# A change to a kernel

A Trainium2 kernel in Tile for eight cores. Each change is traced through the code before it is run; then its result is given, and at the end why.

## The inputs

From the reference program:

~~~python
D_MODEL = 2048
BATCH = 1
SEQ = 512
DEPTH = 1
MEM_LEN = 256
NORM_EPS = 1e-6
DA_HEADS = 8
DA_QK_DIM = 64
DA_V_DIM = 2 * DA_QK_DIM
DA_WIDTH = DA_HEADS * DA_V_DIM
Q_BLOCK = 128
HG_HEADS = 8
HG_DK = 128
HG_DV = 128
HG_WIDTH = HG_HEADS * HG_DV
HG_CHUNK = 64
MIX_WIDTH = DA_WIDTH + HG_WIDTH
DA_Q_COLS = DA_HEADS * 2 * DA_QK_DIM
DA_K_COLS = DA_HEADS * 2 * DA_QK_DIM
DA_V_COLS = DA_WIDTH
HG_KEY_COLS = HG_HEADS * HG_DK
HG_VAL_COLS = HG_HEADS * HG_DV
IN_SIZES = (DA_Q_COLS, DA_K_COLS, DA_V_COLS, HG_KEY_COLS, HG_KEY_COLS, HG_VAL_COLS, HG_VAL_COLS)
IN_COLS = sum(IN_SIZES)
IN_SPLITS = tuple(int(v) for v in np.cumsum(IN_SIZES)[:-1])
REL_BUCKETS = 32
REL_MAX_DIST = 128
CX_HEADS = 4
CX_HEAD_DIM = 128
CX_WIDTH = CX_HEADS * CX_HEAD_DIM
FFN_HIDDEN = ((8 * D_MODEL // 3 + 255) // 256) * 256
kernel_name = "hymba_style_diffattn_hgrn2_hybrid"
~~~

The reference program's inputs, by name, type and shape, before any split over the cores:

~~~text
x: bfloat16 [1, 512, 2048]
mem: bfloat16 [1, 256, 2048]
w_in: bfloat16 [1, 2048, 7168]
w_out: bfloat16 [1, 2048, 2048]
w_cq: bfloat16 [1, 2048, 512]
w_ckv: bfloat16 [1, 2048, 1024]
w_co: bfloat16 [1, 512, 2048]
w_ffn_in: bfloat16 [1, 2048, 11264]
w_ffn_out: bfloat16 [1, 5632, 2048]
mix_pre_g: bfloat16 [1, 2048]
mix_post_g: bfloat16 [1, 2048]
cross_pre_g: bfloat16 [1, 2048]
cross_post_g: bfloat16 [1, 2048]
mem_norm_g: bfloat16 [1, 2048]
ffn_pre_g: bfloat16 [1, 2048]
ffn_post_g: bfloat16 [1, 2048]
da_subln_g: bfloat16 [1, 128]
hg_onorm_g: bfloat16 [1, 128]
lambda_q1: bfloat16 [1, 64]
lambda_k1: bfloat16 [1, 64]
lambda_q2: bfloat16 [1, 64]
lambda_k2: bfloat16 [1, 64]
hg_lb_logits: bfloat16 [1, 1024]
rel_bias: bfloat16 [32, 8]
~~~

## The kernel

This version passes the check below.

~~~python
import numpy as np
import ml_dtypes
from concourse import mybir
import concourse.bass as bass
BF = mybir.dt.bfloat16
F32 = mybir.dt.float32
H16 = mybir.dt.float16
I16 = mybir.dt.int16
A = mybir.AluOpType
F = mybir.ActivationFunctionType
AX = mybir.AxisListType
G8 = [list(range(8))]
ALL = ("core_a", "core_b", "hbm")
NEG = -1.0e30
EPS = 1e-6
SLOT = {3: 0, 4: 1, 0: 2, 1: 3, 2: 4, 5: 5, 6: 6}
BANKS = {"pa": 4, "pm": 2, "pf": 2}
LEVELS = (64, 32, 16, 8, 4, 2, 1)
def input_shard_spec():
    return {
        "w_ckv": (None, None, ALL),
        "w_ffn_out": (None, ALL, None),
    }
def _bucket(d):
    if d < 16:
        return d
    v = 16 + int(np.float32(np.log(np.float32(d) / np.float32(16))) / np.float32(np.log(128 / 16)) * np.float32(16))
    return min(v, 31)
def _consts():
    p = np.arange(128)
    ident = np.eye(128, dtype=np.float32)
    anti = ident[::-1].copy()
    sel = np.zeros((2, 128, 32), np.float32)
    for tl in range(2):
        for q in range(128):
            sel[tl, q, 16 * tl + q % 16] = 1.0
    bfc = np.concatenate([ident, anti, sel[0], sel[1]], axis=1).astype(ml_dtypes.bfloat16)
    hfc = np.concatenate([ident, sel[0], sel[1]], axis=1).astype(np.float16)
    msum = (p[:, None] % 32 == p[None, :] % 32).astype(np.float32) / 2048.0
    msum2 = (p[:, None] % 64 == p[None, :] % 64).astype(np.float32) / 2048.0
    msum16 = (p[:, None] % 16 == p[None, :] % 16).astype(np.float32) / 2048.0
    f32c = np.concatenate([msum2, msum, msum16], axis=1)
    blob = np.concatenate([hfc.view(np.int16), bfc.view(np.int16), f32c.view(np.int16)], axis=1)
    onehot = np.zeros((33, 640), np.float32)
    for y in range(640):
        d = 511 - y
        if d >= 0:
            onehot[_bucket(d), y] = 8.0
        else:
            onehot[32, y] = 1.0
    onehot = onehot.astype(ml_dtypes.bfloat16)
    masks = np.zeros((128, 8, 128), np.int16)
    s = p[:, None]
    t = p[None, :]
    for li, b in enumerate(LEVELS):
        same = (s // (2 * b)) == (t // (2 * b))
        masks[:, li, :] = same & ((s // b) % 2 == 0) & ((t // b) % 2 == 1)
    masks[:, 7, :] = s == t
    return blob, onehot, masks
def kernel(tc, ins, outs):
    nc = tc.nc
    x = ins["x"][0]
    mem = ins["mem"][0]
    w_in = ins["w_in"][0]
    w_out = ins["w_out"][0]
    w_cq = ins["w_cq"][0]
    w_ckv = ins["w_ckv"][0]
    w_co = ins["w_co"][0]
    w_fi = ins["w_ffn_in"][0]
    w_fo = ins["w_ffn_out"][0]
    out = outs[0][0]
    blob, onehot, masks = _consts()
    d_blob = nc.inline_tensor(blob, name="c_blob")
    d_oh = nc.inline_tensor(onehot, name="c_oh")
    d_mask = nc.inline_tensor(masks, name="c_mask")
    d_v = nc.dram_tensor("bias_v", [8, 640], BF)
    d_x2 = nc.dram_tensor("x2_rows", [128, 512], F32)
    pid = nc.sync.partition_id()
    pidg = nc.gpsimd.partition_id()
    with (
        tc.sbuf_pool(name="cst", bufs=1) as cst,
        tc.sbuf_pool(name="wts", bufs=1) as wts,
        tc.sbuf_pool(name="ra", bufs=1) as ra,
        tc.sbuf_pool(name="rb", bufs=1) as rbp,
        tc.sbuf_pool(name="rx", bufs=1) as rx,
        tc.sbuf_pool(name="rw", bufs=1) as rw,
        tc.sbuf_pool(name="rh", bufs=1) as rh,
        tc.sbuf_pool(name="ry", bufs=1) as ry,
        tc.sbuf_pool(name="rz", bufs=1) as rz,
        tc.sbuf_pool(name="act", bufs=1) as act,
        tc.sbuf_pool(name="rot", bufs=2) as rot,
        tc.psum_pool(name="psum", bufs=1) as psp,
        tc.manual_schedule(engines={mybir.EngineType.SP}),
    ):
        def ps(shape, dt=F32, tag="pa"):
            return psp.tile(shape, dt, name=tag, tag=tag, bufs=BANKS[tag])
        nc.scalar.preload_act_table_set("natural_log_exp_and_others")
        epst = cst.tile([128, 1], F32, name="epst")
        nc.vector.memset(epst[:], EPS)
        qz = rh.tile([128, 7, 512], H16, name="qz", offset=0)
        kz = rh.tile([128, 7, 512], H16, name="kz", offset=7168)
        at_in = act.tile([128, 4, 128], H16, name="at_in")
        nc.vector.memset(qz[:], 0.0)
        nc.vector.memset(kz[:], 0.0)
        nc.vector.memset(at_in[:], 0.0)
        xo = rw.tile([128, 1024], BF, name="xo", offset=0)
        xsrc = x[bass.ds(pid * 64, 64), :]
        nc.sync.dma_start(out=xo[:], in_=bass.AP(xsrc.tensor, xsrc.offset, [[1024, 2], [2048, 64], [1, 1024]]))
        mo = rw.tile([128, 512], BF, name="mo", offset=2048)
        msrc = mem[bass.ds(pid * 32, 32), :]
        gmix = cst.tile([16, 128], BF, name="gmix")
        nc.scalar.dma_start(out=gmix[:], in_=ins["mix_pre_g"][0].rearrange("(k p) -> k p", p=128))
        cb = cst.tile([128, 1280], I16, name="cb")
        nc.scalar.dma_start(out=cb[:], in_=d_blob[:])
        chf = cb[:, 0:192].bitcast(H16)
        cbf = cb[:, 192:512].bitcast(BF)
        cf = cb[:, 512:1280].bitcast(F32)
        msum2, msum, msum16 = cf[:, 0:128], cf[:, 128:256], cf[:, 256:384]
        gm4 = cst.tile([4, 512], BF, name="gm4")
        nc.gpsimd.dma_start(out=gm4[:], in_=ins["mem_norm_g"][0].rearrange("(c n) -> c n", c=4))
        g48 = cst.tile([32, 128], BF, name="g48")
        for n, nm in enumerate(("cross_pre_g", "ffn_pre_g")):
            nc.gpsimd.dma_start(out=g48[16 * n : 16 * n + 16, :], in_=ins[nm][0].rearrange("(k p) -> k p", p=128))
        oh = cst.tile([33, 640], BF, name="oh")
        nc.gpsimd.dma_start(out=oh[:], in_=d_oh[:])
        rb = cst.tile([33, 8], BF, name="rb")
        nc.vector.memset(rb[32:33, :], NEG)
        nc.gpsimd.dma_start(out=rb[0:32, :], in_=ins["rel_bias"][:, :])
        lamv = cst.tile([128, 4, 64], BF, name="lamv")
        for n, nm in enumerate(("lambda_q1", "lambda_k1", "lambda_q2", "lambda_k2")):
            nc.gpsimd.dma_start(out=lamv[:, n, :], in_=ins[nm][0:1, :].broadcast_to([128, 64]))
        gv = cst.tile([128, 2, 128], BF, name="gv")
        nc.gpsimd.dma_start(out=gv[:, 0, :], in_=ins["da_subln_g"][0:1, :].broadcast_to([128, 128]))
        nc.gpsimd.dma_start(out=gv[:, 1, :], in_=ins["hg_onorm_g"][0:1, :].broadcast_to([128, 128]))
        ident = cbf[:, 0:128]
        anti = cbf[:, 128:256]
        sel = (cbf[:, 256:288], cbf[:, 288:320])
        ident16 = chf[:, 0:128]
        sel16 = (chf[:, 128:160], chf[:, 160:192])
        win = ra.tile([128, 16, 7, 128], BF, name="win", offset=0)
        wv = w_in.rearrange("(k p) (g c) -> p k g c", p=128, g=7)
        last_win = []
        def sync_dep(inst, on, cls="Sync"):
            tc.add_manual_dep(inst.ins, on.ins.name, mybir.DependencyInfo(getattr(mybir.DependencyClass, cls), mybir.DependencyReason.DATA), reason="order")
        chain = []
        def paced(inst, depth):
            if len(chain) >= depth:
                sync_dep(inst, chain[-depth])
            chain.append(inst)
        def load_win(gs):
            for k in range(0, 16, 4):
                for g in gs:
                    last_win[:] = last_win + [nc.sync.dma_start(out=win[:, k : k + 4, SLOT[g], :], in_=wv[:, k : k + 4, g, bass.ds(pid * 128, 128)])]
        load_win((3, 4))
        nc.sync.dma_start(out=mo[:], in_=bass.AP(msrc.tensor, msrc.offset, [[512, 4], [2048, 32], [1, 512]]))
        def sigmoid(dst, src):
            nc.scalar.activation(dst, src, F.Abs)
            nc.scalar.activation(dst, dst, F.Exp, scale=-1.0)
            nc.scalar.activation(dst, dst, F.Ln, bias=1.0)
            nc.vector.scalar_tensor_tensor(dst, src, 0.0, dst, A.min, A.subtract)
            nc.scalar.activation(dst, dst, F.Exp)
        def rsqrt_cols(dst, src, n, mul=1.0):
            nc.scalar.activation(dst, src, F.Ln, bias=epst[:], scale=mul)
            nc.scalar.activation(dst, dst, F.Exp, scale=-0.5)
        xst = cst.tile([128, 2], F32, name="xst")
        xjk = rw.tile([128, 1024], BF, name="xjk", offset=4096)
        nc.scalar.activation(xjk[:, 0:512], xo[:, 0:512], F.Square, accum_out=xst[:, 0:1])
        nc.vector.scalar_tensor_tensor(xjk[:, 512:1024], xo[:, 512:1024], 1.0, xo[:, 512:1024], A.mult, A.mult, accum_out=xst[:, 1:2])
        rps = ps([128, 1])
        for j in range(2):
            nc.tensor.matmul(rps[:], lhsT=msum2, rhs=xst[:, j : j + 1], start=j == 0, stop=j == 1)
        rx_ = cst.tile([128, 1], F32, name="rx_")
        rsqrt_cols(rx_[:], rps[:], 1)
        gT = cst.tile([128, 4, 16], F32, name="gT")
        gm_ps = ps([128, 16], BF)
        nc.tensor.transpose(gm_ps[:], gmix[:], ident[0:16, 0:16])
        nc.vector.tensor_copy(gT[:, 0, :], gm_ps[:])
        xh = xo[:].bitcast(H16)
        xsend = rw.tile([128, 8, 2, 64], H16, name="xsend", offset=6144)
        xT = [rbp.tile([128, 8, 512], H16, name=f"xT{q}", offset=8192 * q) for q in range(2)]
        for q in range(2):
            nc.vector.tensor_scalar(xh[:, 512 * q : 512 * q + 512], xo[:, 512 * q : 512 * q + 512], rx_[:], None, A.mult)
        for q in range(2):
            tp = ps([128, 4, 2, 64], H16)
            for kk in range(4):
                nc.tensor.transpose(tp[:, kk].rearrange("p c t -> p (c t)"), xh[:, 512 * q + 128 * kk : 512 * q + 128 * kk + 128], ident16)
            gap = gT[:, 0, :].rearrange("p (c k) -> p k c", c=2)[:, 4 * q : 4 * q + 4].unsqueeze(3).broadcast_to([128, 4, 2, 64])
            xready = nc.vector.tensor_mul(xsend[:, 4 * q : 4 * q + 4], tp[:], gap)
        with tc.collective(replica_groups=G8, stream="x", shared_outs=[xT[0][:], xT[1][:]], sems=2) as cc:
            incs = []
            for q in range(2):
                src = xsend[:, 4 * q : 4 * q + 4].rearrange("p k c t -> p (k c t)")
                incs.append(cc.remote_dma_broadcast_einops(xT[q][:], src, remote_sem=cc.sems[q], repeat="R p f -> S p R f"))
            for q in range(2):
                cc.wait_inc(cc.sems[q], incs[q], acquire=[xT[q][:]])
        gT_ps = ps([128, 48], BF)
        gm4v = gm4[:].rearrange("c (p k) -> c k p", k=4)
        for k in range(4):
            nc.tensor.transpose(gT_ps[:, 4 * k : 4 * k + 4], gm4v[:, k], ident[0:4, 0:4])
        nc.tensor.transpose(gT_ps[:, 16:48], g48[:], ident[0:32, 0:32])
        nc.vector.tensor_copy(gT[:, 1, :].rearrange("p (c k) -> p k c", c=4), gT_ps[:, 0:16].rearrange("p (k c) -> p k c", k=4))
        nc.vector.tensor_copy(gT[:, 2:4, :], gT_ps[:, 16:48].rearrange("p (a k) -> p a k", a=2))
        def xk(n):
            q, kk, c = n // 8, (n // 2) % 4, n % 2
            return 8 * c + 4 * q + kk, xT[q][:].rearrange("p R (k c t) -> p k c R t", k=4, c=2)[:, kk, c]
        load_win((0, 1))
        sync_dep(last_win[8], xready)
        vps = ps([8, 512])
        vps2 = ps([8, 128])
        nc.tensor.matmul(vps[:], lhsT=rb[:], rhs=oh[:, 0:512], start=True, stop=True)
        nc.tensor.matmul(vps2[:], lhsT=rb[:], rhs=oh[:, 512:640], start=True, stop=True)
        vsb = cst.tile([8, 640], BF, name="vsb")
        nc.vector.tensor_copy(vsb[:, 0:512], vps[:])
        nc.vector.tensor_copy(vsb[:, 512:640], vps2[:])
        nc.gpsimd.dma_start(out=d_v[:, :], in_=vsb[:])
        tr = cst.tile([128, 512], BF, name="tr")
        row = d_v[bass.ds(pidg, 1), 0:512]
        win_ap = bass.AP(row.tensor, row.offset, [[1, 128], [1, 512]])
        nc.gpsimd.dma_start(out=tr[:], in_=win_ap)
        load_win((2, 5, 6))
        mst = cst.tile([128, 1], F32, name="mst")
        nc.scalar.activation(xjk[:, 0:512], mo[:], F.Square, accum_out=mst[:])
        mps = ps([128, 1])
        nc.tensor.matmul(mps[:], lhsT=msum, rhs=mst[:], start=True, stop=True)
        rm_ = cst.tile([128, 1], F32, name="rm_")
        rsqrt_cols(rm_[:], mps[:], 1)
        mh = mo[:].bitcast(H16)
        nc.vector.tensor_scalar(mh, mo[:], rm_[:], None, A.mult)
        msend = rw.tile([128, 512], H16, name="msend", offset=8192)
        memT = rx.tile([128, 8, 512], H16, name="memT", offset=0)
        tp = ps([128, 4, 4, 32], H16, tag="pm")
        mhv = mh.rearrange("r (p k) -> r k p", k=4)
        for kk in range(4):
            nc.tensor.transpose(tp[:, kk].rearrange("p c t -> p (c t)"), mhv[:, kk], ident16)
        gap = gT[:, 1, :].rearrange("p (c k) -> p k c", c=4).unsqueeze(3).broadcast_to([128, 4, 4, 32])
        nc.vector.tensor_mul(msend[:].rearrange("p (k c t) -> p k c t", k=4, c=4), tp[:], gap)
        with tc.collective(replica_groups=G8, stream="m", shared_outs=[memT[:]], sems=1) as cc:
            inc = cc.remote_dma_broadcast_einops(memT[:], msend[:], remote_sem=cc.sems[0], repeat="R p f -> S p R f")
            mem_trigger = cc.last_trigger
            cc.wait_inc(cc.sems[0], inc, acquire=[memT[:]])
        mask = cst.tile([128, 8, 128], I16, name="mask")
        nc.sync.dma_start(out=mask[:], in_=d_mask[:])
        wckv = wts.tile([128, 16, 128], BF, name="wckv", offset=0)
        nc.sync.dma_start(out=wckv[:].rearrange("p (c k) n -> p c (k n)", c=4), in_=w_ckv.rearrange("(c p k) n -> p c (k n)", c=4, k=4))
        wo = rw.tile([128, 2, 2048], BF, name="wo", offset=16384)
        for b in range(2):
            nc.sync.dma_start(out=wo[:, b, :], in_=w_out[bass.ds(pid * 128 + 1024 * b, 128), :])
        wcq = rw.tile([128, 16, 512], BF, name="wcq", offset=0)
        for k in range(0, 16, 4):
            paced(nc.sync.dma_start(out=wcq[:, k : k + 4, :], in_=w_cq.rearrange("(k p) c -> p k c", p=128)[:, k : k + 4, :]), 3)
        xres = []
        for h in range(2):
            t = act.tile([128, 512], BF, name=f"xres{h}")
            row = x[bass.ds(pid * 16 + 256 * h, 1), :]
            for c in range(4):
                src = bass.AP(row.tensor, row.offset + 512 * c, [[128 * 2048, 2], [2048, 16], [1, 512]])
                nc.sync.dma_start(out=t[32 * c : 32 * c + 32, :], in_=src)
            xres.append(t)
        gpost = {}
        for nm in ("mix_post_g", "cross_post_g", "ffn_post_g"):
            t = cst.tile([128, 512], BF, name=nm)
            g = ins[nm][0:1, :]
            nc.sync.dma_start(out=t[:], in_=bass.AP(g.tensor, g.offset, [[512, 4], [0, 32], [1, 512]]))
            gpost[nm] = t
        qk_mm = {}
        def proj_T(g, R0=0, R1=8):
            p = ps([128, 8, 64], tag="pf")
            for n in range(16):
                k, xv = xk(n)
                mm = nc.tensor.matmul(p[:, R0:R1], lhsT=win[:, k, SLOT[g], :], rhs=xv[:, R0:R1], start=n == 0, stop=n == 15)
            qk_mm[R0 // 4] = mm
            return p[:, R0:R1].rearrange("p R t -> p (R t)")
        pf = proj_T(3)
        az = rh.tile([128, 512], F32, name="az", offset=16384)
        nc.scalar.activation(az[:], pf, F.Abs)
        nc.scalar.activation(az[:], az[:], F.Exp, scale=-1.0)
        nc.scalar.activation(az[:], az[:], F.Ln, bias=1.0)
        lf = rh.tile([128, 512], F32, name="lf", offset=18432)
        lf_op = nc.vector.scalar_tensor_tensor(lf[:], pf, 0.0, az[:], A.min, A.subtract)
        bc = rh.tile([128, 512], F32, name="bc", offset=20480)
        nc.vector.tensor_tensor_scan(bc[:], lf[:], lf[:], 0.0, A.add, A.bypass)
        nc.scalar.activation(az[:], lf[:], F.Exp)
        kh = rh.tile([128, 512], H16, name="kh", offset=22528)
        nc.vector.tensor_scalar(kh[:], az[:], -1.0, 1.0, A.mult, A.add)
        pq = proj_T(4)
        qh = rh.tile([128, 512], H16, name="qh", offset=23552)
        nc.scalar.activation(qh[:], pq, F.Copy)
        lsc = cst.tile([128, 2, 64], F32, name="lsc")
        lsum = cst.tile([128, 2], F32, name="lsum")
        for m in range(2):
            lam_op = nc.vector.scalar_tensor_tensor(lsc[:, m, :], lamv[:, 2 * m, :], 1.0, lamv[:, 2 * m + 1, :], A.mult, A.mult, accum_out=lsum[:, m : m + 1])
            sync_dep(lam_op, lf_op, "NoSync")
        lexp = cst.tile([128, 2], F32, name="lexp")
        nc.scalar.activation(lexp[:], lsum[:], F.Exp)
        nlam = cst.tile([128, 1], F32, name="nlam")
        nc.vector.tensor_sub(nlam[:], lexp[:, 1:2], lexp[:, 0:1])
        nc.vector.tensor_scalar(nlam[:], nlam[:], -0.2, None, A.add)
        gda = cst.tile([128, 128], F32, name="gda")
        lam_op = nc.vector.tensor_scalar(gda[:], gv[:, 0, :], 0.8, None, A.mult)
        ghg = cst.tile([128, 128], F32, name="ghg")
        sync_dep(lam_op, lf_op, "NoSync")
        lam_op = nc.vector.tensor_copy(ghg[:], gv[:, 1, :])
        sync_dep(lam_op, lf_op, "NoSync")
        qd = rh.tile([128, 512], H16, name="qd", offset=24576)
        kd = rh.tile([128, 512], H16, name="kd", offset=25600)
        def qk_half(h):
            for g, dst in ((0, qd), (1, kd)):
                p = proj_T(g, 4 * h, 4 * h + 4)
                nc.scalar.activation(dst[:, 256 * h : 256 * h + 256], p, F.Copy)
        vig = act.tile([128, 4, 384], H16, name="vig")
        sg = act.tile([128, 4, 128], F32, name="sg")
        def proj_tok(i):
            p = ps([128, 384], tag="pf")
            for n in range(16):
                k, xv = xk(n)
                for a in range(2):
                    mm = nc.tensor.matmul(p[64 * a : 64 * a + 64, :], lhsT=xv[:, 2 * i + a], rhs=win[:, k, 4:7, :], start=n == 0, stop=n == 15, skip_group_check=True)
                    behind(mm)
            nc.scalar.activation(vig[:, i, :], p[:], F.Copy)
        pool_ops = []
        def level_ops(b, lo, n, qdst, kdst):
            v = bc[:, lo : lo + 2 * b * n].rearrange("p (n b) -> p n b", b=2 * b)
            if b == 256:
                dd = rh.tile([128, 512], F32, name="ddx", offset=16384)
                ee = rh.tile([128, 512], F32, name="eex", offset=18432)
            else:
                dd = rot.tile([128, 256], F32, name="dd", bufs=2)
                ee = rot.tile([128, 256], F32, name="ee", bufs=2)
            dv = dd[:, 0 : 2 * b * n].rearrange("p (n b) -> p n b", b=2 * b)
            pool_ops.append(nc.gpsimd.tensor_sub(dv, v, v[:, :, b - 1 : b].broadcast_to([128, n, 2 * b])))
            ev = ee[:, 0 : 2 * b * n].rearrange("p (n b) -> p n b", b=2 * b)
            nc.scalar.activation(ev[:, :, 0:b], dv[:, :, 0:b], F.Exp, scale=-1.0)
            nc.scalar.activation(ev[:, :, b : 2 * b], dv[:, :, b : 2 * b], F.Exp)
            qv = qh[:, lo : lo + 2 * b * n].rearrange("p (n b) -> p n b", b=2 * b)
            kv = kh[:, lo : lo + 2 * b * n].rearrange("p (n b) -> p n b", b=2 * b)
            nc.vector.tensor_mul(kdst, kv[:, :, 0:b], ev[:, :, 0:b])
            nc.vector.tensor_mul(qdst, qv[:, :, b : 2 * b], ev[:, :, b : 2 * b])
        kx = act.tile([128, 3, 256], H16, name="kx")
        qx = act.tile([128, 3, 256], H16, name="qx")
        at_x = act.tile([128, 2, 128], H16, name="at_x")
        at_y = act.tile([128, 2, 256], H16, name="at_y")
        def hg_half(h):
            lo = 256 * h
            kd1 = kx[:, h, 0:128].unsqueeze(1)
            qd1 = qx[:, h, 0:128].unsqueeze(1)
            level_ops(128, lo, 1, qd1, kd1)
            for li, b in enumerate(LEVELS):
                n = 128 // b
                qv = qz[:, li, lo : lo + 256].rearrange("p (n b) -> p n b", b=2 * b)
                kv = kz[:, li, lo : lo + 256].rearrange("p (n b) -> p n b", b=2 * b)
                level_ops(b, lo, n, qv[:, :, b : 2 * b], kv[:, :, 0:b])
            px = ps([128, 128])
            behind(nc.tensor.matmul(px[:], lhsT=kx[:, h, 0:128], rhs=qx[:, h, 0:128], start=True, stop=True))
            nc.scalar.activation(at_x[:, h, :], px[:], F.Copy)
            for l2 in range(4):
                pl = ps([128, 2, 2, 128])
                for e in range(2):
                    li = 2 * l2 + e
                    for tl in range(2):
                        t0 = lo + 128 * tl
                        if li < 7:
                            ka, qa = kz[:, li, t0 : t0 + 128], qz[:, li, t0 : t0 + 128]
                        else:
                            ka, qa = kh[:, t0 : t0 + 128], qh[:, t0 : t0 + 128]
                        behind(nc.tensor.matmul(pl[:, e, tl, :], lhsT=ka, rhs=qa, start=True, stop=True, skip_group_check=True))
                for e in range(2):
                    li = 2 * l2 + e
                    nc.vector.copy_predicated(at_in[:, 2 * h : 2 * h + 2, :], mask[:, li, :].unsqueeze(1).broadcast_to([128, 2, 128]), pl[:, e])
        def hg_cross():
            level_ops(256, 0, 1, qx[:, 2, :].unsqueeze(1), kx[:, 2, :].unsqueeze(1))
            py = ps([128, 2, 256])
            for j in range(2):
                nc.tensor.matmul(py[:, j, :], lhsT=kx[:, 2, 128 * j : 128 * j + 128], rhs=qx[:, 2, :], start=True, stop=True, skip_group_check=True)
            nc.scalar.activation(at_y[:], py[:], F.Copy)
        om = [act.tile([128, 256], H16, name=f"om{i}") for i in range(4)]
        ysend = [ry.tile([128, 2048], H16, name=f"ysend{i}", offset=4096 * (i % 2)) for i in range(4)]
        yrecv = [rz.tile([128, 2048], H16, name=f"yrecv{i}", offset=4096 * (i % 2)) for i in range(4)]
        def hg_out(i):
            p = ps([128, 128])
            parts = [(at_in[:, i, :], i)]
            if i % 2 == 1:
                parts.append((at_x[:, i // 2, :], i - 1))
            if i >= 2:
                parts += [(at_y[:, j, 128 * (i - 2) : 128 * (i - 2) + 128], j) for j in range(2)]
            for n, (a, j) in enumerate(parts):
                nc.tensor.matmul(p[:], lhsT=a, rhs=vig[:, j, 128:256], start=n == 0, stop=n == len(parts) - 1)
            th = rot.tile([128, 128], F32, name="th")
            sigmoid(th[:], vig[:, i, 256:384])
            nc.gpsimd.tensor_mul(th[:], th[:], vig[:, i, 256:384])
            nc.gpsimd.tensor_mul(sg[:, i, :], th[:], ghg[:])
            s = rot.tile([128, 1], F32, name="hs")
            junk = rot.tile([128, 128], BF, name="junk")
            nc.scalar.activation(junk[:], p[:], F.Square, accum_out=s[:])
            rsqrt_cols(s[:], s[:], 1, 1.0 / 128)
            nc.vector.scalar_tensor_tensor(om[i][:, 128:256], p[:], s[:], sg[:, i, :], A.mult, A.mult)
        pms = {}
        def da_s(i):
            nk = 128 * (i + 1)
            u0 = 384 - 128 * i
            pm = []
            cs = rot.tile([128, 2], F32, name="cs")
            for m in range(2):
                p = ps([128, 512])
                q = slice(64 * m, 64 * m + 64)
                mm = nc.tensor.matmul(p[:, 0:nk], lhsT=anti, rhs=tr[:, u0:512], start=True, stop=False)
                sync_dep(mm, qk_mm[i // 2], "NoSync")
                behind(mm)
                nc.tensor.matmul(p[:, 0:nk], lhsT=qd[q, 128 * i : 128 * i + 128], rhs=kd[q, 0:nk], start=False, stop=True)
                mx = rot.tile([128, 1], F32, name="mx", bufs=4)
                nc.vector.reduce_max(mx[:], p[:, 0:nk], AX.X)
                nc.vector.tensor_scalar(mx[:], mx[:], -0.125, None, A.mult)
                e = rot.tile([128, 512], H16, name="pe", bufs=4)
                nc.scalar.activation(e[:, 0:nk], p[:, 0:nk], F.Exp, bias=mx[:], scale=0.125, accum_out=cs[:, m : m + 1])
                pm.append(e)
            nc.vector.reciprocal(cs[:], cs[:])
            nc.vector.tensor_mul(cs[:, 1:2], cs[:, 1:2], nlam[:])
            nc.vector.tensor_scalar(pm[1][:, 0:nk], pm[1][:, 0:nk], cs[:, 1:2], None, A.mult)
            nc.vector.scalar_tensor_tensor(pm[0][:, 0:nk], pm[0][:, 0:nk], cs[:, 0:1], pm[1][:, 0:nk], A.mult, A.add)
            pms[i] = pm
        def da_v(i):
            pm = pms[i]
            tp = ps([128, 4, 128], H16)
            for j in range(i + 1):
                nc.tensor.transpose(tp[:, j, :], pm[0][:, 128 * j : 128 * j + 128], ident16)
            aT = rot.tile([128, 4, 128], H16, name="aT")
            nc.vector.tensor_copy(aT[:, 0 : i + 1, :], tp[:, 0 : i + 1, :])
            po = ps([128, 128])
            for j in range(i + 1):
                nc.tensor.matmul(po[:], lhsT=aT[:, j, :], rhs=vig[:, j, 0:128], start=j == 0, stop=j == i)
            s = rot.tile([128, 1], F32, name="ds")
            junk = rot.tile([128, 128], BF, name="junk")
            nc.scalar.activation(junk[:], po[:], F.Square, accum_out=s[:])
            rsqrt_cols(s[:], s[:], 1, 1.0 / 128)
            nc.vector.scalar_tensor_tensor(om[i][:, 0:128], po[:], s[:], gda[:], A.mult, A.mult)
        def evac(n, dst, src):
            if n % 2 == 0:
                nc.vector.tensor_copy(dst, src)
            else:
                nc.scalar.activation(dst, src, F.Copy)
        triggers = []
        def send_rows(dst, src, i):
            with tc.collective(replica_groups=G8, stream=("y", i), shared_outs=[dst[:]], sems=1) as cc:
                inc = cc.remote_dma_broadcast_einops(dst[:], src[:], remote_sem=cc.sems[0], rearrange="R (S r) f -> S (R r) f", sizes={"S": 8, "R": 8})
                triggers.append(cc.last_trigger)
                cc.wait_inc(cc.sems[0], inc, acquire=[dst[:]])
        def out_proj(i):
            tp = ps([128, 2, 128], H16)
            for b in range(2):
                nc.tensor.transpose(tp[:, b, :], om[i][:, 128 * b : 128 * b + 128], ident16)
            oT = rot.tile([128, 2, 128], H16, name="oT")
            nc.vector.tensor_copy(oT[:], tp[:])
            for n in range(4):
                p = ps([128, 512])
                for b in range(2):
                    nc.tensor.matmul(p[:], lhsT=oT[:, b, :], rhs=wo[:, b, 512 * n : 512 * n + 512], start=b == 0, stop=b == 1)
                evac(n, ysend[i][:, 512 * n : 512 * n + 512], p[:])
            send_rows(yrecv[i], ysend[i], i)
        kvall = act.tile([128, 8, 256], H16, name="kvall")
        vmem = act.tile([128, 2, 512], H16, name="vmem")
        def mem_kv():
            mv = memT[:].rearrange("p R (k c t) -> p k c R t", k=4, c=4)
            p = ps([128, 8, 32], tag="pm")
            for k in range(16):
                nc.tensor.matmul(p[:], lhsT=wckv[:, k, :], rhs=mv[:, k % 4, k // 4], start=k == 0, stop=k == 15)
            kvs = act.tile([128, 256], H16, name="kvs")
            nc.scalar.activation(kvs[:], p[:].rearrange("p R t -> p (R t)"), F.Copy)
            with tc.collective(replica_groups=G8, stream="kv", shared_outs=[kvall[:]], sems=1) as cc:
                inc = cc.remote_dma_broadcast_einops(kvall[:], kvs[:], remote_sem=cc.sems[0], repeat="R p f -> S p R f")
                cc.wait_inc(cc.sems[0], inc, acquire=[kvall[:]])
        def mem_v():
            tp = ps([128, 2, 4, 128], H16, tag="pm")
            for mb in range(2):
                for hd in range(4):
                    nc.tensor.transpose(tp[:, mb, hd, :], kvall[:, 4 + hd, 128 * mb : 128 * mb + 128], ident16)
            nc.vector.tensor_copy(vmem[:], tp[:].rearrange("p m h d -> p m (h d)"))
        def row_rstd(src, nm, ms=None):
            s = rot.tile([128, 1], F32, name=nm + "s")
            junk = rot.tile([128, 512], BF, name="junk5", bufs=1)
            nc.scalar.activation(junk[:, 0 : src.shape[-1]], src, F.Square, accum_out=s[:])
            p = ps([128, 1], tag="pm")
            nc.tensor.matmul(p[:], lhsT=msum if ms is None else ms, rhs=s[:], start=True, stop=True)
            r = rot.tile([128, 1], F32, name=nm + "r")
            rsqrt_cols(r[:], p[:], 1)
            return r
        red_mm = []
        def behind(mm):
            if red_mm:
                sync_dep(mm, red_mm[0], "NoSync")
        def reduce_rows(rec, sl, after=None):
            p = ps([128, 512], tag="pm")
            for c in range(4):
                for tl in range(2):
                    mm = nc.tensor.matmul(p[32 * c : 32 * c + 32, :], lhsT=sl[tl], rhs=rec[tl][:, 512 * c : 512 * c + 512], start=tl == 0, stop=tl == 1, skip_group_check=True)
                    if after is not None:
                        sync_dep(mm, after, "NoSync")
            red_mm[:] = [mm]
            return p
        def diag(r, nm):
            d = rot.tile([128, 128], H16, name="diag", bufs=2)
            nc.vector.tensor_scalar(d[:], ident16, r, None, A.mult)
            return d
        def gained(p, gain, dt=F32, nm="yn"):
            y = rot.tile([128, 512], dt, name=nm, bufs=1)
            nc.vector.tensor_mul(y[:], p[:], gain[:])
            return y
        hsend = [act.tile([128, 512], H16, name=f"hsend{h}") for h in range(2)]
        hall = [[rh.tile([128, 8, 256], H16, name=f"hall{h}{q}", offset=8192 * h + 4096 * q) for q in range(2)] for h in range(2)]
        x2s = []
        def middle_steps(h):
            p = reduce_rows(yrecv[2 * h : 2 * h + 2], sel16, ffn_mm.get((0, 0)))
            r0 = row_rstd(p[:], f"x1_{h}")
            y = gained(p, gpost["mix_post_g"], H16, "y16")
            d0 = diag(r0[:], "d0")
            tp = ps([128, 4, 4, 32], tag="pm")
            for kk in range(4):
                dst = tp[:, kk].rearrange("p c t -> p (c t)")
                nc.tensor.matmul(dst, lhsT=xres[h][:, 128 * kk : 128 * kk + 128], rhs=ident, start=True, stop=False, skip_group_check=True)
                nc.tensor.matmul(dst, lhsT=y[:, 128 * kk : 128 * kk + 128], rhs=d0[:], start=False, stop=True, skip_group_check=True)
            h1T = rot.tile([128, 4, 4, 32], H16, name="h1T", bufs=1)
            gap = gT[:, 2, :].rearrange("p (c k) -> p k c", c=4).unsqueeze(3).broadcast_to([128, 4, 4, 32])
            nc.vector.tensor_mul(h1T[:], tp[:], gap)
            x1 = act.tile([128, 512], F32, name=f"x1_{h}")
            nc.vector.scalar_tensor_tensor(x1[:], y[:], r0[:], xres[h][:], A.mult, A.add)
            r1 = row_rstd(x1[:], f"c{h}")
            pq = ps([128, 128], tag="pm")
            for hd in range(4):
                for k in range(16):
                    nc.tensor.matmul(pq[:, 32 * hd : 32 * hd + 32], lhsT=wcq[:, k, 128 * hd : 128 * hd + 128], rhs=h1T[:, k % 4, k // 4, :], start=k == 0, stop=k == 15, skip_group_check=True)
            if h == 0:
                mem_v()
            qx_ = rot.tile([128, 128], H16, name="qxs", bufs=1)
            nc.vector.tensor_copy(qx_[:], pq[:])
            psc = ps([128, 256], tag="pm")
            for hd in range(4):
                nc.tensor.matmul(psc[32 * hd : 32 * hd + 32, :], lhsT=qx_[:, 32 * hd : 32 * hd + 32], rhs=kvall[:, hd, :], start=True, stop=True, skip_group_check=True)
            mx = rot.tile([128, 1], F32, name="cmx")
            nc.vector.reduce_max(mx[:], psc[:], AX.X)
            rs = rot.tile([128, 1], F32, name="crs")
            nc.vector.tensor_scalar(rs[:], r1[:], 128.0 ** -0.5, None, A.mult)
            nc.vector.scalar_tensor_tensor(mx[:], mx[:], -1.0, rs[:], A.mult, A.mult)
            pe = rot.tile([128, 256], H16, name="cpe", bufs=1)
            ss = rot.tile([128, 1], F32, name="css")
            nc.scalar.activation(pe[:], psc[:], F.Exp, bias=mx[:], scale=rs[:], accum_out=ss[:])
            nc.vector.reciprocal(ss[:], ss[:])
            nc.vector.tensor_scalar(pe[:], pe[:], ss[:], None, A.mult)
            tp = ps([128, 2, 128], H16, tag="pm")
            for mb in range(2):
                nc.tensor.transpose(tp[:, mb, :], pe[:, 128 * mb : 128 * mb + 128], ident16)
            pT = rot.tile([128, 2, 128], H16, name="cpT", bufs=1)
            nc.vector.tensor_copy(pT[:], tp[:])
            po = ps([128, 128], tag="pm")
            for hd in range(4):
                for mb in range(2):
                    nc.tensor.matmul(po[:, 32 * hd : 32 * hd + 32], lhsT=vmem[:, mb, 128 * hd : 128 * hd + 128], rhs=pT[:, mb, 32 * hd : 32 * hd + 32], start=mb == 0, stop=mb == 1, skip_group_check=True)
            ox = rot.tile([128, 128], H16, name="cox", bufs=1)
            nc.vector.tensor_copy(ox[:], po[:])
            py = ps([128, 512], tag="pm")
            for hd in range(4):
                for c in range(4):
                    nc.tensor.matmul(py[32 * c : 32 * c + 32, :], lhsT=ox[:, 32 * hd : 32 * hd + 32], rhs=wco[:, hd, 512 * c : 512 * c + 512], start=hd == 0, stop=hd == 3, skip_group_check=True)
            ry_ = row_rstd(py[:], f"x2_{h}")
            y = gained(py, gpost["cross_post_g"])
            x2h = rot.tile([128, 512], H16, name="x2h", bufs=1)
            nc.vector.scalar_tensor_tensor(x2h[:], y[:], ry_[:], x1[:], A.mult, A.add)
            r2 = row_rstd(x2h[:], f"f{h}")
            x2 = rh.tile([128, 512], F32, name=f"x2_{h}", offset=16384 + 2048 * h)
            nc.vector.scalar_tensor_tensor(x2[:], y[:], ry_[:], x1[:], A.mult, A.add)
            x2s.append(x2)
            d2 = diag(r2[:], "d2")
            yield
            with tc.collective(replica_groups=G8, stream=("h", h), shared_outs=[hall[h][0][:], hall[h][1][:]], sems=2) as cc:
                incs = []
                for q in range(2):
                    tp = ps([128, 2, 4, 32], tag="pm")
                    for kk in range(2):
                        c0 = 128 * (2 * q + kk)
                        nc.tensor.matmul(tp[:, kk].rearrange("p c t -> p (c t)"), lhsT=x2h[:, c0 : c0 + 128], rhs=d2[:], start=True, stop=True, skip_group_check=True)
                    gap = gT[:, 3, :].rearrange("p (c k) -> p k c", c=4)[:, 2 * q : 2 * q + 2].unsqueeze(3).broadcast_to([128, 2, 4, 32])
                    piece = hsend[h][:, 256 * q : 256 * q + 256]
                    nc.vector.tensor_mul(piece.rearrange("p (k c t) -> p k c t", k=2, c=4), tp[:], gap)
                    incs.append(cc.remote_dma_broadcast_einops(hall[h][q][:], piece, remote_sem=cc.sems[q], repeat="R p f -> S p R f"))
                for q in range(2):
                    cc.wait_inc(cc.sems[q], incs[q], acquire=[hall[h][q][:]])
        steps = {}
        def middle(h):
            if h not in steps:
                steps[h] = middle_steps(h)
            next(steps[h], None)
        hid = [(ra, wts)[h].tile([128, 6, 256], BF, name=f"hid{h}", offset=(24576, 0)[h]) for h in range(2)]
        zsend = [ry.tile([128, 2048], BF, name=f"zsend{i}", offset=4096 * (i % 2)) for i in range(4)]
        zrecv = [rz.tile([128, 2048], BF, name=f"zrecv{i}", offset=4096 * (i % 2)) for i in range(4)]
        ffn_mm = {}
        def ffn_in(h, js):
            hv = [hall[h][q][:].rearrange("p R (k c T r) -> p k c T R r", k=2, c=4, T=2) for q in range(2)]
            for j in js:
                p = ps([128, 2, 256], tag="pa")
                m = 128 if j < 5 else 64
                for u in range(2 if j < 5 else 1):
                    for n in range(16):
                        kk, c = n // 4, n % 4
                        mm = nc.tensor.matmul(p[:, u, :], lhsT=wfi[u][:, 4 * c + kk, 128 * j : 128 * j + 128], rhs=hv[kk // 2][:, kk % 2, c], start=n == 0, stop=n == 15, skip_group_check=True)
                ffn_mm[h, j] = mm
                gate = p[0:m, 0, :]
                up = p[:, 1, :] if j < 5 else p[64:128, 0, :]
                th = rot.tile([128, 256], F32, name="fth", bufs=2)
                sigmoid(th[0:m, :], gate)
                nc.vector.tensor_mul(th[0:m, :], th[0:m, :], gate)
                nc.vector.tensor_mul(hid[h][0:m, j, :], th[0:m, :], up)
        def ffn_out(h, T):
            i = 2 * h + T
            for n in range(4):
                p = ps([128, 512], tag="pa")
                for j in range(6):
                    m = 128 if j < 5 else 64
                    nc.tensor.matmul(p[:], lhsT=hid[h][0:m, j, 128 * T : 128 * T + 128], rhs=wfo[0:m, j, 512 * n : 512 * n + 512], start=j == 0, stop=j == 5)
                evac(n, zsend[i][:, 512 * n : 512 * n + 512], p[:])
            send_rows(zrecv[i], zsend[i], i)
        fin = [rh.tile([128, 8, 512], BF, name=f"fin{h}", offset=8192 * h) for h in range(1)]
        def finish(h):
            p = reduce_rows(zrecv[2 * h : 2 * h + 2], sel)
            r = row_rstd(p[:], f"z{h}")
            y = gained(p, gpost["ffn_post_g"])
            o = act.tile([128, 512], BF, name=f"x3_{h}")
            nc.vector.scalar_tensor_tensor(o[:], y[:], r[:], x2s[h][:], A.mult, A.add)
            with tc.collective(replica_groups=G8, stream=("f", h), shared_outs=[fin[h][:]], sems=1) as cc:
                inc = cc.remote_dma_broadcast_einops(fin[h][:], o[:], remote_sem=cc.sems[0], repeat="R p f -> S p R f")
                cc.wait_inc(cc.sems[0], inc, acquire=[fin[h][:]])
            for c in range(4):
                for tl in range(2):
                    r0 = 256 * h + 128 * tl
                    dst = out[r0 : r0 + 128, 512 * c : 512 * c + 512].rearrange("(R r) f -> r R f", r=16)
                    eng = nc.sync if (c + tl) % 2 == 0 else nc.scalar
                    eng.dma_start(out=dst, in_=fin[h][32 * c + 16 * tl : 32 * c + 16 * tl + 16, :, :])
        gp8 = cst.tile([128, 256], BF, name="gp8")
        g = ins["ffn_post_g"][0:1, :]
        nc.gpsimd.dma_start(out=gp8[:], in_=bass.AP(g.tensor, g.offset, [[256, 8], [0, 16], [1, 256]]))
        x2p = []
        finT = [rh.tile([128, 8, 256], BF, name=f"finT{T}", offset=8192 + 4096 * T) for T in range(2)]
        def x2_eighths():
            nc.gpsimd.dma_start(out=d_x2[:, :], in_=x2s[1][:])
            for T in range(2):
                x2p.append(rx.tile([128, 256], F32, name=f"x2p{T}", offset=1024 * T))
                for c in range(4):
                    src = bass.AP(d_x2, (32 * c + 16 * T) * 512, [[256, 2], [512, 16], [1, 256]])
                    nc.gpsimd.dma_start(out=x2p[T][32 * c : 32 * c + 32, :], in_=src)
        def finish_tile(T):
            p = ps([128, 256], tag="pm")
            for c in range(4):
                for a in range(2):
                    c0 = 256 * (2 * c + a)
                    nc.tensor.matmul(p[32 * c : 32 * c + 32, :], lhsT=sel[a], rhs=zrecv[2 + T][:, c0 : c0 + 256], start=a == 0, stop=a == 1, skip_group_check=True)
            r = row_rstd(p[:], f"zt{T}", msum16)
            y = rot.tile([128, 256], F32, name="yt", bufs=1)
            nc.vector.tensor_mul(y[:], p[:], gp8[:])
            o = rx.tile([128, 256], BF, name=f"x3t{T}", offset=2048 + 512 * T)
            nc.vector.scalar_tensor_tensor(o[:], y[:], r[:], x2p[T][:], A.mult, A.add)
            with tc.collective(replica_groups=G8, stream=("t", T), shared_outs=[finT[T][:]], sems=1) as cc:
                inc = cc.remote_dma_broadcast_einops(finT[T][:], o[:], remote_sem=cc.sems[0], repeat="R p f -> S p R f")
                cc.wait_inc(cc.sems[0], inc, acquire=[finT[T][:]])
            for c in range(8):
                r0 = 256 + 128 * T
                dst = out[r0 : r0 + 128, 256 * c : 256 * c + 256].rearrange("(R r) f -> r R f", r=16)
                eng = nc.sync if c % 2 == 0 else nc.scalar
                eng.dma_start(out=dst, in_=finT[T][16 * c : 16 * c + 16, :, :])
        def _w(f, n):
            def g(*a):
                with nc.named_scope(n + '_'.join(str(q)[:2] for q in a)):
                    return f(*a)
            return g
        qk_half = _w(qk_half, 'qk_half')
        da_s = _w(da_s, 'da_s')
        da_v = _w(da_v, 'da_v')
        proj_tok = _w(proj_tok, 'proj_tok')
        hg_half = _w(hg_half, 'hg_half')
        hg_cross = _w(hg_cross, 'hg_cross')
        hg_out = _w(hg_out, 'hg_out')
        out_proj = _w(out_proj, 'out_proj')
        mem_kv = _w(mem_kv, 'mem_kv')
        x2_eighths = _w(x2_eighths, 'x2_eighths')
        middle = _w(middle, 'middle')
        finish_tile = _w(finish_tile, 'finish_tile')
        ffn_in = _w(ffn_in, 'ffn_in')
        ffn_out = _w(ffn_out, 'ffn_out')
        finish = _w(finish, 'finish')
        qk_half(0)
        da_s(0)
        da_s(1)
        proj_tok(0)
        hg_half(0)
        proj_tok(1)
        sync_dep(mem_trigger, pool_ops[7], "NoSync")
        da_v(0)
        da_v(1)
        hg_out(0)
        hg_out(1)
        out_proj(0)
        out_proj(1)
        qk_half(1)
        mem_kv()
        wco = rx.tile([128, 4, 2048], BF, name="wco", offset=0)
        for k in range(4):
            ld = nc.sync.dma_start(out=wco[:, k, :], in_=w_co[128 * k : 128 * k + 128, :])
            if k == 0:
                sync_dep(ld, triggers[1])
            paced(ld, 3)
        proj_tok(2)
        hg_cross()
        middle(0)
        proj_tok(3)
        wfg = ra.tile([128, 16, 768], BF, name="wfg", offset=0)
        wfu = rbp.tile([128, 16, 704], BF, name="wfu", offset=0)
        wfi = (wfg, wfu)
        hg_half(1)
        middle(0)
        da_s(2)
        da_s(3)
        da_v(2)
        da_v(3)
        hg_out(2)
        hg_out(3)
        out_proj(2)
        out_proj(3)
        fv = w_fi.rearrange("(k p) c -> p k c", p=128)
        for c0, cn, kn in ((0, 256, 8), (256, 448, 4)):
            for u in range(2):
                for k in range(0, 16, kn):
                    src = fv[:, k : k + kn, bass.ds(pid * 704 + 5632 * u + c0, cn)]
                    paced(nc.sync.dma_start(out=wfi[u][:, k : k + kn, c0 : c0 + cn], in_=src), 3)
        nc.gpsimd.tensor_copy(wfg[:, :, 704:768], wfu[:, :, 640:704])
        ffn_in(0, (0,))
        middle(1)
        middle(1)
        x2_eighths()
        wfo = rw.tile([128, 6, 2048], BF, name="wfo", offset=0)
        for j in range(5):
            paced(nc.sync.dma_start(out=wfo[:, j, :], in_=w_fo[128 * j : 128 * j + 128, :]), 3)
        nc.sync.dma_start(out=wfo[0:64, 5, :], in_=w_fo[640:704, :])
        ffn_in(0, range(1, 6))
        ffn_out(0, 0)
        ffn_out(0, 1)
        finish(0)
        ffn_in(1, range(6))
        ffn_out(1, 0)
        ffn_out(1, 1)
        finish_tile(0)
        finish_tile(1)
~~~

## The check

Each version is built for the chip and then run in the instruction-level simulator with its race detector on. The run must end, and the outputs must be finite and agree with the reference within bounds. A version can fail by a data race, a semaphore race, a deadlock, NaN or inf, wrong values, a read of memory that it has not written, or a refusal by the build. The simulator fills memory that was never written with NaN and refuses most reads of bytes that still belong to an earlier tile. Tile gives a tile its slot at its first write; tiles of one tag take their slots in the order in which the code first writes them, while other ready work may be reordered; a deadlock over slots is found when the kernel is built.

## Change 1, to the kernel above

~~~diff
--- before.py
+++ after.py
@@ -468,10 +468,10 @@
                 inc = cc.remote_dma_broadcast_einops(kvall[:], kvs[:], remote_sem=cc.sems[0], repeat="R p f -> S p R f")
                 cc.wait_inc(cc.sems[0], inc, acquire=[kvall[:]])
         def mem_v():
-            tp = ps([128, 2, 4, 128], H16, tag="pm")
+            tp = ps([128, 2, 4, 128], H16, tag="pf")
             for mb in range(2):
                 for hd in range(4):
-                    nc.tensor.transpose(tp[:, mb, hd, :], kvall[:, 4 + hd, 128 * mb : 128 * mb + 128], ident16)
+                    behind(nc.tensor.transpose(tp[:, mb, hd, :], kvall[:, 4 + hd, 128 * mb : 128 * mb + 128], ident16))
             nc.vector.tensor_copy(vmem[:], tp[:].rearrange("p m h d -> p m (h d)"))
         def row_rstd(src, nm, ms=None):
             s = rot.tile([128, 1], F32, name=nm + "s")
@@ -526,8 +526,6 @@
             for hd in range(4):
                 for k in range(16):
                     nc.tensor.matmul(pq[:, 32 * hd : 32 * hd + 32], lhsT=wcq[:, k, 128 * hd : 128 * hd + 128], rhs=h1T[:, k % 4, k // 4, :], start=k == 0, stop=k == 15, skip_group_check=True)
-            if h == 0:
-                mem_v()
             qx_ = rot.tile([128, 128], H16, name="qxs", bufs=1)
             nc.vector.tensor_copy(qx_[:], pq[:])
             psc = ps([128, 256], tag="pm")
@@ -706,14 +704,15 @@
         proj_tok(2)
         hg_cross()
         middle(0)
+        da_s(2)
+        da_s(3)
+        mem_v()
         proj_tok(3)
         wfg = ra.tile([128, 16, 768], BF, name="wfg", offset=0)
         wfu = rbp.tile([128, 16, 704], BF, name="wfu", offset=0)
         wfi = (wfg, wfu)
         hg_half(1)
         middle(0)
-        da_s(2)
-        da_s(3)
         da_v(2)
         da_v(3)
         hg_out(2)
~~~

### Trace

1. The diff in order.
- Hunk 1, `mem_v`: `tp` moves from tag "pm" (2 banks) to "pf" (2 banks). Each of the eight transposes is wrapped in `behind`. The destination stays `vmem`.
- Hunk 2, `middle_steps`: the `if h == 0: mem_v()` between the `pq` matmuls and `qx_` goes.
- Hunk 3, main sequence: after the first `middle(0)` come `da_s(2)`, `da_s(3)` and `mem_v()`, then `proj_tok(3)`. The two `da_s` calls after the second `middle(0)` go. Tags touched: "pa", "pf", "pe", "cs", "mx".

2. The bank size of the new `tp`: 2·4·128 elements of 2 bytes is 2048 bytes per partition, which is one PSUM bank of 2 KiB as the Trainium skill's PSUM page gives it. The other "pf" users are `proj_T`, at most 8·64·4 = 2048 bytes, and `proj_tok`, 384·4 = 1536 bytes. Tag "pf" keeps the same slot size. The transposes write H16 from H16 input, which is the input dtype, and VectorE reads the tile. This is legal.

3. Can the "pf" slots jam? Before `mem_v` the last "pf" tile is that of `proj_tok(2)`, released by its `vig` copy; the next is that of `proj_tok(3)`. With two slots, `tp` waits at most for an earlier evacuation that does not depend on `mem_v`. No loop of waits is seen on this tag itself.

4. `behind` adds a NoSync edge to `red_mm[0]`, both on TensorE. At the time of `mem_v()`, `red_mm` holds the last matmul of `reduce_rows` from `middle(0)`, traced earlier. The edge points backwards, so it makes no cycle. The same holds for the `behind(mm)` inside the moved `da_s` calls.

5. The moved `da_s(2)` reads `qd[q, 256:384]` and `kd[q, 0:384]`; `da_s(3)` reads `qd[q, 384:512]` and `kd[q, 0:512]`. `qk_half(1)` writes columns 256:512 of both and is issued before `mem_kv()`, so the data exists. `sync_dep(mm, qk_mm[i // 2])` takes `qk_mm[1]`, set by that call. `nlam` and `tr` are early constants.

6. Slots of the moved `da_s`: "pe" has four. `da_s(0)` and `da_s(1)` took all four, and `da_v(0)` and `da_v(1)`, traced before, are their last readers. `da_s(2)` and `da_s(3)` take the four again and hold them until `da_v(2)` and `da_v(3)`. Nothing in `hg_half(1)` or the second `middle(0)` uses "pe". The "cs" tiles have two slots and end within each call. This closes.

7. Who writes `vmem` before its first read? The only writer is `nc.vector.tensor_copy(vmem[:], ...)` in `mem_v`. The only reader is in `middle_steps`: `nc.tensor.matmul(po[:, 32 * hd : 32 * hd + 32], lhsT=vmem[:, mb, 128 * hd : 128 * hd + 128], ...)`.
`middle(0)` creates the generator and runs `next` once, up to the `yield`. That `yield` stands after `d2 = diag(r2[:], "d2")`. On the way come `reduce_rows`, `pq`, `psc`, `pe`, `pT`, `po`, `ox`, `py`, `x2h`. So the eight `po` matmuls (hd 0 to 3, mb 0 and 1) are traced in the first `middle(0)`.

8. Is there an earlier call to `mem_v`? The main sequence has `mem_kv()` after `qk_half(1)`, but it writes only `kvs` and `kvall`. `mem_v` is not wrapped by `_w` and has now one call, after the first `middle(0)`, `da_s(2)` and `da_s(3)`. So the first read of `vmem` precedes its first write in the order of the code. Before the change the call stood ahead of `po`, inside the same step.

9. Can the scheduler put this right by reordering? Dependencies follow the traced accesses: a read before a write becomes write-after-read, so the copy is held behind the `po` matmuls instead of the reverse. `vmem` comes from `act.tile([128, 2, 512], ...)` with one slot and has no memset; a slot is given at the first write, which has not happened when `po` reads it. The first trip, hd = 0, mb = 0, reads `vmem[:, 0, 0:128]` with no content; the last reads `vmem[:, 1, 384:512]` likewise.

10. How does it show? The read takes bytes never written under that name. They are fresh, filled with NaN, or belong to whatever lies there, and the check refuses such a read. Later effects, NaN through `ox`, `py` and `x2h`, would come after. Whether the tracing itself stops at the tile without a slot is not shown by the printed lines.

11. Weighing: tags, banks, edges and `da_s` operands close. The `vmem` read ahead of its writer is certain on every schedule and first meets the check as a read of unwritten memory. A build stop or deadlock over the tile's missing slot is less likely.

Verdict before the run: it reads memory that it has not written, or goes out of bounds (chance of passing: 3 in 100).

### Result

The version read memory that it had not written, or went out of bounds.

~~~text
concourse.bass_interp.WorkerFailure: Worker process crashed during simulation: 1 (exit code 1), 3 (exit code 1), 5 (exit code 1), 6 (exit code 1), 7 (exit code 1), 8 (exit code 1)
Worker 1 raised RuntimeError: Attempt to read data for sbuf tensor vmem_386 (id: 75) accessed memory that's uninitialized
(The other workers' errors are in this exception's `raised`, and on stderr.)
~~~

## Trying a fix

Step 7 found it: worker 1's message names sbuf tensor `vmem_386`, the `vmem` tile that the `po` matmuls read in the first `middle(0)`, ahead of the late `mem_v()`. The call has to be traced before those matmuls, here by moving it ahead of that `middle(0)`; the errors of the other listed workers are not printed.

~~~diff
--- before.py
+++ after.py
@@ -704,8 +704,8 @@
         proj_tok(2)
         hg_cross()
+        mem_v()
         middle(0)
         da_s(2)
         da_s(3)
-        mem_v()
         proj_tok(3)
         wfg = ra.tile([128, 16, 768], BF, name="wfg", offset=0)
~~~

The copy into `vmem` is now traced before its only reader, and `kvall` is announced earlier by `mem_kv()`. The "pf" order stays `proj_tok(2)`, `mem_v`, `proj_tok(3)`, with two slots. `red_mm` is still empty at the new place, so `behind` adds no edge there; that changes order only, as the data edges remain. The early `da_s` calls keep their four "pe" slots. A second fault that the early stop hid is the remaining risk, and it looks small. Chance of passing: 88 in 100.

The patched version passed the check.

The run confirms that the moved call removes the uninitialized read and that no second fault showed; the patched version was not run on a chip. The patch cures the fault. It gives up one part of the change: with `red_mm` empty, `behind` no longer queues the eight transposes after the reduction. Restoring the guarded call ahead of `po` would keep that edge, but takes hunk 2 back; this was not tried.

## Why change 1 failed

The deciding rule is that a read needs an earlier write in the order of the code: a copy traced later is ordered behind the read, never ahead of it. It comes from the code and the message. Before the change, the `if h == 0:` call ahead of `po` in the generator protected these lines.

A chip would be harmed as well, by the code: in the first half (h = 0) the cross-attention would take as its values whatever bytes lay in that slot; `middle(1)` comes after the copy (not run).

The trace in hindsight. The verdict before the run was right. Step 7 decided it, finding the sole writer and the sole reader and running the generator to its `yield`; steps 8 and 9 closed the earlier-call and reordering escapes. Step 6 is false in part: `da_v` reads only `pm[0]`, so it is the last reader of two of the four "pe" tiles; the two `pm[1]` tiles are last read by the `scalar_tensor_tensor` at the end of `da_s`, and they are not held until `da_v(2)` and `da_v(3)`. The slots close all the same, and the verdict does not rest on it. The result settles the doubt of steps 10 and 11: building did not stop on the tile, and the simulator refused the read as uninitialized. The passing run of the patched version bears out that tags, slots and `da_s` operands close.

To carry over. When a call that fills a buffer is moved, check that it still stands, in the order of the code, before the first read of that buffer. Where the read is in a generator, follow each `next` up to its `yield` to find where the read is traced.
